# A change to a kernel

A Trainium2 kernel in raw Bass. Each change is traced through the code before it is run; then its result is given, and at the end why.

## The inputs

From the reference program:

~~~python
D_MODEL = 1024
BATCH = 1
SEQ = 256
DEPTH = 2
HEAD_DIM = 64
N_HEADS_A = 4
N_HEADS_B = 4
N_HEADS_C = 4
N_HEADS_D = 4
WA = N_HEADS_A * HEAD_DIM
WB = N_HEADS_B * HEAD_DIM
WC = N_HEADS_C * HEAD_DIM
WD = N_HEADS_D * HEAD_DIM
MIX_WIDTH = WA + WB + WC + WD
DIFF_HALF = HEAD_DIM // 2
Q_BLOCK = 128
MOBA_BLOCK = 256
MOBA_TOPK = 3
DSA_Q_RANK = 128
DSA_KV_RANK = 128
IDX_HEADS = 4
IDX_DIM = 64
DSA_TOPK_MAX = 256
T5_BUCKETS = 32
T5_MAX_DIST = 128
N_BIAS_HEADS = N_HEADS_A + N_HEADS_B + N_HEADS_D
D_FF = 2816
CONV_WIDTH = 3
EPS = 1e-6
NEG = -1e30
SPLIT_SIZES = (WA, WA, WA,
               WB, WB, WB,
               WC, WC, WC, N_HEADS_C, WC,
               DSA_Q_RANK, DSA_KV_RANK, IDX_DIM, IDX_HEADS)
IN_COLS = sum(SPLIT_SIZES)
kernel_name = "hybrid_parallel_heads_diff_moba_fox_dsa_convffn"
_drawn_inputs = setup_inputs
def setup_inputs(seed: int = 0) -> dict:
    key = jax.random.key(seed)
    ks = jax.random.split(key, 20)
    f32 = jnp.float32
    def nrm(k, shape, scale):
        return jax.random.normal(k, shape, f32) * scale
    return {
        "x": nrm(ks[0], (BATCH, SEQ, D_MODEL), 1.0),
        "c": nrm(ks[1], (BATCH, D_MODEL), 1.0),
        "w_ada": nrm(ks[2], (DEPTH, D_MODEL, 6 * D_MODEL), D_MODEL ** -0.5),
        "b_ada": nrm(ks[3], (DEPTH, 6 * D_MODEL), 0.02),
        "norm1_gain": 1.0 + nrm(ks[4], (DEPTH, D_MODEL), 0.02),
        "w_in": nrm(ks[5], (DEPTH, D_MODEL, IN_COLS), D_MODEL ** -0.5),
        "f_bias": 2.0 + nrm(ks[6], (DEPTH, N_HEADS_C), 0.5),
        "diff_lambda": nrm(ks[7], (DEPTH, 4, DIFF_HALF), 0.1),
        "diff_subln_gain": 1.0 + nrm(ks[8], (DEPTH, HEAD_DIM), 0.02),
        "w_dq_up": nrm(ks[9], (DEPTH, DSA_Q_RANK, WD), DSA_Q_RANK ** -0.5),
        "w_didx_q": nrm(ks[10], (DEPTH, DSA_Q_RANK, IDX_HEADS * IDX_DIM), DSA_Q_RANK ** -0.5),
        "w_dkv_up": nrm(ks[11], (DEPTH, DSA_KV_RANK, 2 * WD), DSA_KV_RANK ** -0.5),
        "w_out": nrm(ks[12], (DEPTH, MIX_WIDTH, D_MODEL), MIX_WIDTH ** -0.5),
        "t5_table": nrm(ks[13], (T5_BUCKETS, N_BIAS_HEADS), 0.5),
        "norm2_gain": 1.0 + nrm(ks[14], (DEPTH, D_MODEL), 0.02),
        "w_ffn_up": nrm(ks[15], (DEPTH, D_MODEL, 2 * D_FF), D_MODEL ** -0.5),
        "ffn_conv_w": nrm(ks[16], (DEPTH, CONV_WIDTH, 2 * D_FF), CONV_WIDTH ** -0.5),
        "ffn_conv_b": nrm(ks[17], (DEPTH, 2 * D_FF), 0.02),
        "w_ffn_down": nrm(ks[18], (DEPTH, D_FF, D_MODEL), D_FF ** -0.5),
        "final_gain": 1.0 + nrm(ks[19], (D_MODEL,), 0.02),
    }
def setup_inputs(seed=0):
    import zlib
    import numpy as np
    out = dict(_drawn_inputs(seed))
    spreads = {}
    factors = {'norm1_gain': 4.199,
     'diff_lambda': 3.941,
     'diff_subln_gain': 7.942,
     'norm2_gain': 2.919,
     'ffn_conv_b': 3.515,
     'final_gain': 2.887}
    for name, (base, spread) in spreads.items():
        noise = np.random.default_rng([zlib.crc32(name.encode()), seed]).standard_normal(out[name].shape)
        drawn = base * np.exp(spread * noise) if base else spread * noise
        out[name] = __import__('jax').numpy.asarray(drawn.astype(out[name].dtype))
    for name, factor in factors.items():
        out[name] = (out[name] * factor).astype(out[name].dtype)
    return out
~~~

## The kernel

This version passes the check below. Parts that the changes do not touch are left out, as marked.

~~~python
import math
from contextlib import ExitStack
import concourse.bass as bass
import numpy as np
from concourse import mybir
F32 = mybir.dt.float32
F32R = mybir.dt.float32r
ACT = mybir.ActivationFunctionType
ALU = mybir.AluOpType
AX = mybir.AxisListType
P = 128
EPS = 1e-6
BIG = 1e30
TAKEN = -3e38
D_MODEL, SEQ, DEPTH, D_FF = 1024, 256, 2, 2816
HEAD, HALF, HEADS = 64, 32, 4
GROUP = HEADS * HEAD
KT = D_MODEL // P
TT = SEQ // P
UC = 256
# ... lines 21 to 23 left out
TOPK = min(256, SEQ // 4)
# ... lines 25 to 31 left out
IN_UNITS = [("tail", 512, TAIL - 512), ("tail", 256, 256), ("tail", 0, 256)]
NARROW = TAIL - 512
IN_UNITS += [(what, g, UC) for g in range(3) for what in "qkv"]
NI = len(IN_UNITS)
# ... lines 36 to 42 stand in the diff
V_W0, V_W1 = 128, 128 + 2 * FT
V_W2, V_FIN = 256, 256 + 2 * FT
VROWS = [64 + 2 * FT, 4 * FT, 2 * FT + KT]
def bucket_rows():
    y = np.arange(384)
    dist = SEQ - 1 - y
# ... lines 49 to 58 left out
SETUP_ADA = NA // 3
# ... lines 60 to 74 left out
def direct_units():
    units = [("ada", 0, u) for u in range(SETUP_ADA)]
    for l in range(DEPTH):
        for e in layer_schedule(l):
            if e[0] == "latents":
                units.append(("dsa", l, 0))
            elif e[0] == "pair":
# ... lines 82 to 86 left out
    return units
def layer_schedule(l):
    s = []
# ... lines 90 to 105 stand in the diff
            if m % 4 == 3:
                s.append(("heads", m // 4))
            if m == 7:
                s.append(("subln", 0))
            if m == 9:
# ... lines 111 to 118 stand in the diff
        at[0] += len(scored)
        if scored:
# ... lines 121 to 126 stand in the diff
    s += early[0:1]
    s += [("split_hi", 3), ("latents_norm", 0), ("split_lo", 3), ("unit", 2, 0, 4)]
    s += [("pair_turn",) + e[1:] for e in early[0:1]] + [("pair_turn",) + p for p in gap[0:1]]
    s += early[1:2]
    s += [("unit", 2, 4, KT), ("evac", 2), ("latents", 0)]
# ... lines 132 to 174 stand in the diff
        if i + RAW < NI + NO + 2:
            s.append(("split_lo", i + RAW))
    s.append(("mean", NO - 1))
    return s
def trunk(nc, x, c, w_ada, b_ada, norm1_gain, w_in, f_bias, diff_lambda, diff_subln_gain, w_dq_up,
# ... lines 180 to 186 left out
    with ExitStack() as ctx:
        def sb(name, shape, dt=F32):
            return ctx.enter_context(nc.sbuf_tensor(name, shape, dt))
        def sem(name):
            return ctx.enter_context(nc.semaphore(name))
        bank = [ctx.enter_context(nc.psum_tensor(f"bank{i}", [P, 512], F32)) for i in range(8)]
# ... lines 193 to 196 left out
        xT = sb("xT", [P, KT, SEQ])
        act_hi = sb("act_hi", [P, KT, SEQ], F32R)
        act_lo = sb("act_lo", [P, KT, SEQ], F32R)
        mlp_hi = sb("mlp_hi", [P, 2, SEQ], F32R)
        mlp_lo = sb("mlp_lo", [P, 2, SEQ], F32R)
        qkT = sb("qkT", [P, 4, 2, 2, SEQ])
        qiT = sb("qiT", [P, 2, SEQ])
        kiT = sb("kiT", [P, SEQ])
        v_sb = sb("v_sb", [P, 4, TT, GROUP])
# ... lines 206 to 211 stand in the diff
        mod = sb("mod", [P, DEPTH, 48])
        amp = sb("amp", [P, 2, KT])
        cond = sb("cond", [P, KT, 32])
        ada_row = sb("ada_row", [P, 512])
        ident = sb("ident", [P, P])
# ... lines 217 to 237 left out
        pair = sb("pair", [P, TT, 4, HEAD])
        half = sb("half", [P, 8])
        nrm = sb("nrm", [P, TT * HEADS])
        score = sb("score", [P, 3, P])
# ... lines 242 to 253 stand in the diff
        wide = work[:, 0:KT * SEQ].rearrange("p (k t) -> p k t", k=KT)
        buck = own_bias[0:BUCKETS + 1, 0, :, :].rearrange("p b k -> p (b k)")
        diag = own_bias[0:3 * HEADS, 1, :, :].rearrange("p b k -> p (b k)")
        gate_c = tail[:, :, T_GC:T_GC + GROUP]
        x_tok = heads_out[:, :, :, :].rearrange("p g t n -> p (g t n)").rearrange("p (t n) -> p t n", t=TT)
        rows_in = v_sb[:, 0:3, :, :].rearrange("p g t n -> p (g t n)")[:, 0:DEPTH * 384].rearrange(
            "p (l r n) -> p l r n", l=DEPTH, r=3)
        rstd = bank[7][:, SEQ:2 * SEQ]
        final = v_sb[:, :, :, :].rearrange("p g t n -> p (g t n)").rearrange("p (k t) -> p k t", k=KT)
        raw_in = [sem(f"raw_in{i}") for i in range(RAW)]
# ... lines 264 to 286 left out
        unit_used = sem("unit_used")
# ... lines 288 to 299 left out
        first_half = sem("first_half")
# ... lines 301 to 307 left out
        in_read = sem("in_read")
# ... lines 309 to 326 left out
        own_ready = sem("own_ready")
        low_ready = sem("low_ready")
# ... lines 329 to 335 left out
        idx_acc = sem("idx_acc")
# ... lines 337 to 355 left out
        def unit_no(l, i):
            return PER_LAYER * l + i
        def vector_rows(l, t):
            return 2 * FT if (l, t) == (1, 2) else VROWS[t]
        def wait_raw(eng, n):
            eng.wait_ge(raw_in[n % RAW], 16 * (n // RAW + 1))
# ... lines 362 to 368 left out
        def unit_bank(i):
            return bank[i % 2 if i < NI else i - NI]
# ... lines 371 to 373 left out
            return bank[GAP_BANK.get((l, u), 7)]
        def ada_no(l, u):
# ... lines 376 to 381 stand in the diff
            return bank[4][:, 0:SEQ] if ct == KT - 1 else bank[ct // 2][:, (ct % 2) * SEQ:(ct % 2 + 1) * SEQ]
        def early_tiles(n):
# ... lines 384 to 437 left out
        def _(sp):
# ... lines 439 to 454 left out
            def load_unit(l, i):
                n = unit_no(l, i)
                if n >= RAW:
                    sp.wait_ge(lo_done, n - RAW + 1)
# ... lines 459 to 467 left out
                sp.dma_start(dst, src).then_inc(raw_in[n % RAW], 16)
# ... lines 469 to 551 left out
        def _(pool):
# ... lines 553 to 562 left out
            nc.gpsimd.affine_select(out=upto[:, :], in_=upto[:, :], compare_op=ALU.is_ge, fill=0.0, base=0,
                                    pattern=[[1, SEQ]], channel_multiplier=-1).then_inc(consts, 1)
            def ada_sum(l, u):
# ... lines 566 to 575 left out
                for step in range(1, 3):
# ... lines 577 to 579 left out
                    nc.gpsimd.tensor_tensor(w[:, 0:m], w[:, 0:m], w[:, m:2 * m], ALU.add).then_inc(ada_added, 1)
# ... lines 581 to 583 left out
                nc.gpsimd.tensor_tensor(ada_row[:, half], w[:, 0:UC], w[:, UC:2 * UC], ALU.add).then_inc(ada_summed, 1)
# ... lines 585 to 587 left out
            def sum_squares(n):
                for k in range(1, early_tiles(n)):
# ... lines 590 to 592 left out
                    nc.gpsimd.tensor_tensor(wide[:, 0, :], wide[:, 0, :], wide[:, k, :], ALU.add).then_inc(
# ... lines 594 to 596 left out
            for l in range(DEPTH):
# ... lines 598 to 600 left out
                for e in schedules[l]:
# ... lines 602 to 607 left out
                    elif e[0] == "forget":
                        pool.wait_ge(lf_ready, l + 1)
                        nc.gpsimd.tensor_copy(lf_wide, fz[:, 3, :].unsqueeze(2).to_broadcast([P, TT * HEADS, P])).then_inc(
                            lfw_ready, 1)
                    elif e[0] == "choose" and e[1] == 0:
                        pool.wait_ge(idx_acc, 2 * HEADS * (l + 1))
                        nc.gpsimd.affine_select(out=score[:, 0::2, :], in_=score[:, 0::2, :], compare_op=ALU.is_ge,
                                                fill=-BIG, base=0, pattern=[[0, 2], [-1, P]],
                                                channel_multiplier=1).then_inc(score_masked, 1)
                    elif e[0] == "forget_up":
                        for h in range(HEADS):
                            pool.wait_ge(ck_ready, HEADS * l + h + 1)
                            nc.gpsimd.affine_select(out=own_bias[:, h, 0::2, :], in_=own_bias[:, h, 0::2, :],
# ... lines 621 to 637 stand in the diff
                    for e in mlp_ada(l, j):
                        ada_sum(e[1], e[2])
            sum_squares(2 * DEPTH)
            inverse_root(2 * DEPTH)
        @block.tensor
        def _(pe):
            def product3(dst, lhs, rhs, first, last, check=False):
                (lh, ll), (rh, rl) = lhs, rhs
                pe.matmul(dst, lh, rh, start=first, stop=False, skip_group_check=check)
                pe.matmul(dst, lh, rl, start=False, stop=False, skip_group_check=check)
                return pe.matmul(dst, ll, rh, start=False, stop=last, skip_group_check=check)
# ... lines 649 to 677 left out
            turned = [SETUP_ADA]
# ... lines 679 to 689 left out
            def mean_early(n):
                if n:
                    pe.wait_ge(mod_ready, turned[0])
# ... lines 693 to 714 left out
            def unit_product(l, i, bk, wait_act=None, k0=0, k1=KT):
                n = unit_no(l, i)
                pe.wait_ge(lo_done, n + 1)
                width = unit_width(i) if i < NI else UC
                wh = w_hi[n % RAW][:, 0:KT * width].rearrange("p (k n) -> p k n", k=KT)
                wl = w_lo[n % RAW][:, 0:KT * width].rearrange("p (k n) -> p k n", k=KT)
                if width < P:
                    for k in range(k0, k1):
                        if wait_act is not None:
                            pe.wait_ge(act_lo_ready, wait_act + k + 1)
                        mm = product3(bk[0:width, 0:SEQ], (wh[:, k, :], wl[:, k, :]), (act_hi[:, k, :], act_lo[:, k, :]),
# ... lines 726 to 743 stand in the diff
                pe.wait_ge(lo_done, n + 1)
                wh = w_hi[n % RAW][:, :].rearrange("p (k n) -> p k n", k=KT)
                wl = w_lo[n % RAW][:, :].rearrange("p (k n) -> p k n", k=KT)
# ... lines 747 to 754 stand in the diff
                return pe.transpose(bank[b][:, c0:c0 + n], rows_in[0:n, l, t, :], ident[0:n, 0:n])
            pe.wait_ge(consts, 2)
            pe.wait_ge(c_in, 16)
            pe.transpose(bank[0][:, 0:KT], c_rows[:, :], ident[0:KT, 0:KT]).then_inc(c_turned, 1)
# ... lines 759 to 792 left out
            def scores(l, first):
                for part in range(2):
                    for m in (first, first + 1):
                        g, h, comp = MAPS[m]
                        if part == 0 and m < 2:
# ... lines 798 to 803 stand in the diff
                        if part == 0:
                            pe.matmul(bank[2 + m % 2][:, 0:P], q[:, 0:P], k[:, 0:P], start=True, stop=True)
# ... lines 806 to 808 left out
            for l in range(DEPTH):
# ... lines 810 to 812 left out
                for e in schedules[l]:
                    st, i = e[0], e[1]
                    if st == "unit":
                        if 2 <= i < NI + 2:
                            pe.wait_ge(in_read, NI * l + i - 1)
                        elif i >= NI + 2:
                            pe.wait_ge(low_ready, 2 * NM * (l + 1))
# ... lines 820 to 825 left out
                        if e[3] == KT:
                            mm.then_inc(unit_used, 1)
# ... lines 828 to 834 left out
                    elif st == "narrow":
                        pe.wait_ge(in_read, NI * l + 1)
# ... lines 837 to 851 left out
                    elif st == "latents_up":
                        pe.wait_ge(latT_read, 2 * l + 2)
                        pe.wait_ge(mod_ready, turned[0])
# ... lines 855 to 877 left out
                    elif st == "forget_up":
                        pe.wait_ge(lf_ready, l + 1)
                        pe.wait_ge(mod_ready, turned[0])
# ... lines 881 to 895 left out
                    elif st == "probs":
# ... lines 897 to 901 left out
                        pe.wait_ge(exp_ready, 2 * (NM * l + i) + 2)
                        for b in range(3):
                            mm = pe.transpose(bank[4 + n % 2][:, b * P:(b + 1) * P], soft[i % 3][:, b, :], ident[:, :])
                        mm.then_inc(t_ready, 1)
                    elif st == "values":
                        g, h, comp = MAPS[i]
                        slot, quad = i % 4, i // 4
# ... lines 909 to 914 stand in the diff
                        pe.matmul(o[:, 0, slot, :], pt[:, 0, :], v[:, 0, :], start=True, stop=True)
                        pe.matmul(o[:, 1, slot, :], pt[:, 1, :], v[:, 0, :], start=True, stop=False)
                        pe.matmul(o[:, 1, slot, :], pt[:, 2, :], v[:, 1, :], start=False, stop=True).then_inc(
                            pv_ready, 1)
                    elif st == "turn":
                        n = turn_no[("turn", i, 0)]
                        wait_turned(pe, l, n - 2)
                        pe.wait_ge(group_ready, 4 * l + i + 1)
# ... lines 923 to 929 stand in the diff
                        for which in range(2):
                            mm = unit_product(l, NI + NO + which, bank[which], None if which else KT * (norm + 1),
                                              k, k + 1)
                            if k == KT - 1:
                                mm.then_inc(unit_used, 1)
                def up(j, which):
                    pe.wait_ge(conv_read, 2 * (STEPS * l + j - 1) + which + 1)
                    unit_product(l, NI + NO + 3 * j - 1 + which, bank[which]).then_inc(unit_used, 1)
                def down_product(j):
# ... lines 939 to 942 left out
                    wh = w_hi[n % RAW][:, :].rearrange("p (f n) -> p f n", f=2)
                    wl = w_lo[n % RAW][:, :].rearrange("p (f n) -> p f n", f=2)
# ... lines 945 to 951 left out
                    mm.then_inc(unit_used, 1)
# ... lines 953 to 955 left out
                for j in range(1, STEPS):
# ... lines 957 to 961 left out
                    if j == 1:
                        pe.wait_ge(mod_ready, turned[0])
# ... lines 964 to 977 left out
        def _(act):
            def split_hi(n, width=UC):
                wait_raw(act, n)
                if n >= RAW:
                    act.wait_ge(unit_used, n - RAW + 1)
# ... lines 983 to 1003 left out
            def modulated(n, l, shift):
                for k in range(KT):
                    act.wait_ge(scaled, KT * n + k + 1)
                    nc.scalar.activation(act_hi[:, k, :], wide[:, k, :], ACT.Identity,
                                         bias=mod[:, l, shift + k:shift + k + 1]).then_inc(act_hi_ready, 1)
# ... lines 1009 to 1030 left out
            for l in range(DEPTH):
# ... lines 1032 to 1035 left out
                for e in schedules[l]:
# ... lines 1037 to 1045 left out
                    elif st == "evac":
                        kind, g, width = IN_UNITS[i]
                        act.wait_ge(unit_used, unit_no(l, i) + 1)
                        src = bank[i % 2][:, 0:2 * width].rearrange("p (t n) -> p t n", t=2)
                        if width < P:
                            nc.scalar.activation(narrow, bank[i % 2][0:width, 0:SEQ], ACT.Copy).then_inc(in_read, 1)
                        elif kind == "tail":
                            nc.scalar.activation(tail[:, :, g:g + width], src, ACT.Copy).then_inc(in_read, 1)
                        elif kind == "v":
                            nc.scalar.activation(v_sb[:, g, :, :], src, ACT.Copy).then_inc(in_read, 1)
                        else:
                            nc.scalar.activation(qkT[:, g, "qk".index(kind), :, :], src, ACT.Copy,
                                                 scale=-SCALE[g] if kind == "q" else 1.0).then_inc(in_read, 1)
# ... lines 1059 to 1062 left out
                    elif st == "latents":
# ... lines 1064 to 1066 left out
                        nc.scalar.activation(kiT[:, :], bank[4][:, 0:SEQ], ACT.Copy).then_inc(latT_read, 1)
                    elif st == "latents_up":
# ... lines 1069 to 1077 left out
                        nc.scalar.activation(v_sb[:, 3, :, :], two(5), ACT.Copy).then_inc(up_read, 1)
                    elif st == "forget":
# ... lines 1080 to 1084 left out
                        nc.scalar.activation(fz[:, 1, :], fz[:, 1, :], ACT.Ln, bias=one[:, :]).then_inc(fe_ready, 1)
                    elif st == "index":
                        for h in (i,):
                            act.wait_ge(s_ready, SC * l + h + 1)
                            if h >= 2:
                                act.wait_ge(idx_acc, 2 * (HEADS * l + h - 1))
                            nc.scalar.activation(relu[h % 2], bank[2 + h % 2][:, 0:384].rearrange("p (b k) -> p b k", b=3),
                                                 ACT.Relu).then_inc(idx_relu, 1)
                    elif st == "forget_up":
# ... lines 1094 to 1100 left out
                        for h in range(HEADS):
                            ck = bank[4 + h // 2][:, (h % 2) * SEQ:(h % 2 + 1) * SEQ]
                            nc.scalar.activation(own_bias[:, h, 0, :], ck[:, 0:P], ACT.Identity, bias=ncq[:, h:h + 1])
                            nc.scalar.activation(own_bias[:, h, 1:3, :], ck.rearrange("p (b k) -> p b k", b=2),
                                                 ACT.Identity, bias=ncq[:, HEADS + h:HEADS + h + 1]).then_inc(ck_ready, 1)
                    elif st == "softmax":
                        m = NM * l + i
                        dst = soft[i % 3]
                        for t, part in ((0, dst[:, 0, :]), (1, dst[:, 1:3, :])):
                            act.wait_ge(low_ready, 2 * m + t + 1)
# ... lines 1111 to 1113 left out
                    elif st == "probs":
                        n = turn_no[("probs", i)]
                        if n % 2 == 0:
                            act.wait_ge(t_ready, NT * l + n + 1)
                            if i >= 3:
                                act.wait_ge(pv_ready, NM * l + i - 2)
                            nc.scalar.activation(probT[i % 3], bank[4][:, 0:384].rearrange("p (b q) -> p b q", b=3),
                                                 ACT.Copy).then_inc(pt_act, 1)
# ... lines 1122 to 1129 stand in the diff
                        square(2 * l + 1, 2 * i)
                        square(2 * l + 1, 2 * i + 1)
                first = unit_no(l, NI + NO)
                modulated(2 * l + 1, l, 3 * KT)
                take_rows(*GAP_PAIRS[2 * l + 1][0])
                def last_tap(j, which):
                    o = which if j == 0 else 3 * j - 1 + which
                    act.wait_ge(unit_used, first + o + 1)
                    if j > 0:
                        act.wait_ge(prod_done, STEPS * l + j)
                    for f in range(2):
                        ch = which * FT + 2 * j + f
                        nc.scalar.activation(conv[:, which, f, :], bank[which][:, f * SEQ:(f + 1) * SEQ], ACT.Identity,
                                             scale=vec[:, l, V_W2 + ch:V_W2 + ch + 1],
                                             bias=vec[:, l, V_CB + ch:V_CB + ch + 1]).then_inc(tap_ready, 1)
                for j in range(STEPS):
# ... lines 1146 to 1157 left out
                    if j > 0:
                        act.wait_ge(unit_used, first + 3 * j + 2)
                    nc.scalar.activation(mlp_hi[:, :, :], prod, ACT.Copy).then_inc(mlp_hi_ready, 1)
# ... lines 1161 to 1173 left out
        def _(dve):
# ... lines 1175 to 1179 left out
            def split_lo(n, width=UC):
# ... lines 1181 to 1184 left out
            def take_mean(n):
                dve.wait_ge(ms_ready, n + 1)
                nc.vector.tensor_scalar(root[:, :], bank[7][:, 0:TT], EPS, None, ALU.add).then_inc(ms_inv, 1)
            def modulated(n, l, which):
                dve.wait_ge(rstd_ready, n + 1)
                shift = 3 * KT * which
                def low_half(k):
                    dve.wait_ge(act_hi_ready, KT * n + k + 1)
                    nc.vector.scalar_tensor_tensor(act_lo[:, k, :], wide[:, k, :], mod[:, l, shift + k:shift + k + 1],
                                                   act_hi[:, k, :].bitcast(F32), ALU.add, ALU.subtract).then_inc(
# ... lines 1195 to 1201 left out
            def residual(l, gate, kt, src):
                nc.vector.scalar_tensor_tensor(xT[:, kt, :], src, mod[:, l, gate * KT + kt:gate * KT + kt + 1],
                                               xT[:, kt, :], ALU.mult, ALU.add).then_inc(x_new, 1)
            def take_mod(l, u):
# ... lines 1206 to 1208 left out
                nc.vector.tensor_reduce(mod[:, l, s], pair_bank(l, u)[:, :].rearrange("p (c g r) -> p c g r", g=4, r=32)[:, :, :, 0],
                                        AX.X, ALU.add).then_inc(mod_ready, 2)
                dve.wait_ge(mod_ready, n)
                nc.vector.tensor_tensor(mod[:, l, s], mod[:, l, s], vec[:, l, V_BADA + 2 * u:V_BADA + 2 * u + 4],
                                        ALU.add).then_inc(mod_done, 1)
            def take_columns(l, u, n):
                dve.wait_ge(ada_turned, ada_no(l, u + n))
                nc.vector.tensor_tensor(mod[:, l, 2 * u:2 * (u + n)], bank[7][:, 0:2 * n],
                                        vec[:, l, V_BADA + 2 * u:V_BADA + 2 * (u + n)], ALU.add).then_inc(mod_ready, n)
# ... lines 1218 to 1234 left out
            nc.vector.tensor_reduce(lam_ex[:, :], lam_pr[:, :, :], AX.X, ALU.add).then_inc(lam_sem, 1)
# ... lines 1236 to 1250 left out
            for l in range(DEPTH):
# ... lines 1252 to 1256 left out
                for e in schedules[l]:
# ... lines 1258 to 1262 left out
                    elif st == "latents_norm":
                        dve.wait_ge(in_read, NI * l + 2)
# ... lines 1265 to 1282 left out
                    elif st == "forget":
                        dve.wait_ge(in_read, NI * l + 3)
# ... lines 1285 to 1292 left out
                    elif st == "index":
                        for h in (i,):
                            dve.wait_ge(idx_relu, HEADS * l + h + 1)
                            if h:
                                dve.wait_ge(idx_acc, 2 * (HEADS * l + h))
                            for t, b in ((0, slice(0, 1)), (1, slice(1, 3))):
                                w = tail[:, t, T_WIDX + h:T_WIDX + h + 1]
                                if h == 0:
                                    nc.vector.tensor_scalar(score[:, b, :], relu[0][:, b, :], w, None,
                                                            ALU.mult).then_inc(idx_acc, 1)
                                else:
                                    nc.vector.scalar_tensor_tensor(score[:, b, :], relu[h % 2][:, b, :], w,
                                                                   score[:, b, :], ALU.mult, ALU.add).then_inc(idx_acc, 1)
                    elif st == "choose":
                        if i == 0:
                            dve.wait_ge(score_masked, l + 1)
                        for b in (slice(0, 1), slice(1, 3)):
                            part = score[:, b, :].rearrange("p b k -> p (b k)")
                            own(nc.vector.max(top8[:, :], part))
                            own(nc.vector.match_replace(part, top8[:, :], part, TAKEN))
                        if i == TOPK // 8 - 1:
                            nc.vector.tensor_scalar(score[:, :, :], score[:, :, :], TAKEN / 2, BIG, ALU.is_gt,
                                                    ALU.mult).then_inc(chosen, 1)
                    elif st == "softmax":
                        g, h, comp = MAPS[i]
                        dve.wait_ge(s_ready, SC * l + HEADS + i + 1)
                        if g < 2:
                            if l == 0 and i == 0:
                                dve.wait_ge(bias_in, 16 * (P // REPEAT))
                            b = bias[:, 4 * g + h, :]
# ... lines 1323 to 1332 stand in the diff
                                                       ALU.min, low[:, i % 3, 0:1]).then_inc(low_ready, 1)
                        nc.vector.tensor_tensor_reduce(soft[i % 3][:, 1:3, :], s[:, 1:3, :], biases[1], 1.0, 3e38,
                                                       ALU.add, ALU.min, low[:, i % 3, 1:2]).then_inc(low_ready, 1)
                    elif st == "probs":
                        n = turn_no[("probs", i)]
                        if n % 2:
                            dve.wait_ge(t_ready, NT * l + n + 1)
                            if i >= 3:
                                dve.wait_ge(pv_ready, NM * l + i - 2)
                            nc.vector.tensor_copy(probT[i % 3], bank[5][:, 0:384].rearrange("p (b q) -> p b q", b=3)).then_inc(
                                pt_dve, 1)
                    elif st == "heads":
                        own(nc.vector.reciprocal(rinv[:, :, :], rsum[:, i % 2, :, :]))
# ... lines 1346 to 1352 stand in the diff
                        if i < 2:
                            dve.wait_ge(o_read, 5 * l + i + 1)
                            for t in range(TT):
                                last = nc.vector.scalar_tensor_tensor(
                                    heads_out[:, 0, t, i * P:(i + 1) * P].rearrange("p (h d) -> p h d", h=2),
                                    pair[:, t, 1::2, :], nlam[:, l:l + 1], pair[:, t, 0::2, :], ALU.mult, ALU.add)
# ... lines 1359 to 1366 left out
                    elif st == "subln":
# ... lines 1368 to 1371 left out
                        own(nc.vector.tensor_scalar(nrm[:, :], nrm[:, :], 1.0 / HEAD, EPS, ALU.mult, ALU.add))
                        nc.vector.reciprocal(nrm[:, :], nrm[:, :]).then_inc(sub_ss, 1)
                    elif st == "subln_end":
                        dve.wait_ge(sub_root, l + 1)
                        a_heads = heads_out[:, 0, :, :].rearrange("p t (h d) -> p (t h) d", h=HEADS)
                        own(nc.vector.tensor_tensor(a_heads, a_heads, nrm[:, :].unsqueeze(2).to_broadcast(
                            [P, TT * HEADS, HEAD]), ALU.mult))
                        nc.vector.tensor_tensor(a_heads, a_heads, gain64[:, l, :].unsqueeze(1).to_broadcast(
                            [P, TT * HEADS, HEAD]), ALU.mult).then_inc(group_ready, 1)
# ... lines 1381 to 1389 stand in the diff
                            wait_mod(NA * l + PAIR_TO)
                            amplitudes(l, 1)
                        if i == NO - 1:
                            dve.wait_ge(first_half, l + 1)
                            residual(l, 2, 2 * i, out_part_of(2 * i))
                        dve.wait_ge(unit_used, unit_no(l, NI + i) + 1)
                        if i < NO - 1:
# ... lines 1397 to 1437 left out
                for k in range(KT):
                    if k < KT - 1:
                        dve.wait_ge(down_ready, 4 * l + (1, 1, 2, 2, 3, 3, 4)[k])
                    else:
                        dve.wait_ge(unit_used, unit_no(l + 1, 0))
# ... lines 1443 to 1455 left out
def kernel(**inputs):
# ... lines 1457 to 1464 left out
    args = [nc.dram_tensor(n, a.shape, mybir.dt.from_np(a.dtype), kind="ExternalInput").ap() for n, a in arrays.items()]
    args.append(nc.dram_tensor("out_0", (1, SEQ, D_MODEL), F32, kind="ExternalOutput").ap())
# ... lines 1467 to 1469 left out
~~~

## The check

Each version is built for the chip and then run in the instruction-level simulator with its race detector on. The run must end, and the outputs must be finite and agree with the reference within bounds. A version can fail by a data race, a semaphore race, a deadlock, NaN or inf, wrong values, a read of memory that it has not written, or a refusal by the build. The simulator fills memory that was never written with NaN and refuses most reads of bytes that still belong to an earlier tile.

## Change 1, to the kernel above

~~~diff
--- before.py
+++ after.py
@@ -36,7 +36,9 @@
 NO = D_MODEL // UC
 PER_LAYER = NI + NO + 3 * STEPS
 RAW = 3
-MAPS = [(0, h, c) for h in range(4) for c in range(2)] + [(g, h, 0) for g in (1, 2, 3) for h in range(4)]
+MAPS = [(0, h, c) for h in range(4) for c in range(2)] + [(g, h, 0) for g in (1, 3, 2) for h in range(4)]
+TURNS = [0, 1, 3, 2]
+OUT_K = [k for g in TURNS for k in (2 * g, 2 * g + 1)]
 NM = len(MAPS)
 SCALE = [HALF ** -0.5, HEAD ** -0.5, HEAD ** -0.5, HEAD ** -0.5]
 V_BADA, V_N1, V_N2, V_CB = 0, 48, 56, 64
@@ -90,16 +92,9 @@
     pairs = [("pair", l, u) for u in range(PAIR_FROM[l], PAIR_TO, 2)]
     early, late = (pairs[:2], pairs[2:]) if l == 0 else ([], pairs)
     gap = GAP_PAIRS.get(2 * l, [])
-    turning = []
     choose = [("choose", r) for r in range(TOPK // 8)]
     scored, turned = [], []
     at = [0]
-    def next_pair():
-        turning.append(late.pop(0))
-        s.append(turning[0])
-    def turn_pair():
-        if turning:
-            s.append(("pair_turn",) + turning.pop()[1:])
     def values(ms):
         for m in ms:
             s.append(("values", m))
@@ -111,8 +106,7 @@
                 s.append(("subln_end", 0))
     def maps(n):
         nonlocal scored, turned
-        for m in scored:
-            s.append(("probs", m))
+        s.extend(("probs", m) for m in scored)
         values(turned)
         turned = scored
         scored = list(range(at[0], min(at[0] + n, NM)))
@@ -121,6 +115,14 @@
             s.append(("scores", scored[0]))
         for m in scored:
             s.append(("softmax", m))
+    def split(i):
+        s.extend([("split_hi", i), ("split_lo", i)])
+    def choice():
+        s.append(choose.pop(0))
+    def pair():
+        s.append(late[0])
+    def pair_turn():
+        s.append(("pair_turn",) + late.pop(0)[1:])
     for k in range(KT):
         s += [("unit", 0, k, k + 1), ("unit", 1, k, k + 1)]
     s += [("evac", 0), ("evac", 1), ("narrow", 0)]
@@ -132,43 +134,81 @@
     s += [("pair_turn",) + e[1:] for e in early[1:2]] + [("pair_turn",) + p for p in gap[1:2]]
     s += [("split_hi", 4), ("split_lo", 4)]
     s += [("split_hi", 5), ("split_lo", 5), ("forget", 0)]
-    for i in range(3, NI):
+    def first_half(i):
         s.append(("unit", i, 0, KT // 2))
-        turn_pair()
-        s += [("unit", i, KT // 2, KT), ("evac", i)]
-        if i in (5, 7, 9, 11):
-            next_pair()
-        if i == 3:
-            s.append(("latents_up", 0))
-        if i == 4:
-            s += [("forget_up", 0), ("index", 0), ("index", 1)]
-        if i == 5:
-            s += [("index", 2), ("index", 3)]
-        s.append(("split_hi", i + RAW))
-        if i >= 5:
-            maps(2)
-        if i != NI - 1:
-            s.append(("split_lo", i + RAW))
-        if i >= 5:
-            s += choose[:2 if i in (6, 7) else 1]
-            choose = choose[2 if i in (6, 7) else 1:]
+    def second_half(i):
+        s.extend([("unit", i, KT // 2, KT), ("evac", i)])
+    s += [("unit", 3, 0, KT), ("evac", 3), ("latents_up", 0)]
+    split(6)
+    first_half(4)
+    s += [("index", 0), ("index", 1)]
+    second_half(4)
+    s += [("forget_up", 0), ("index", 2), ("index", 3)]
+    split(7)
+    maps(2)
+    first_half(5)
+    choice()
+    second_half(5)
+    s.append(("split_hi", 8))
+    maps(2)
+    s.append(("split_lo", 8))
+    choice()
+    first_half(6)
+    pair()
+    choice()
+    second_half(6)
+    s.append(("split_hi", 9))
+    maps(2)
+    s.append(("split_lo", 9))
+    choice()
+    first_half(7)
+    pair_turn()
+    maps(2)
+    choice()
+    second_half(7)
+    s.append(("split_hi", 10))
+    maps(2)
+    s.append(("split_lo", 10))
+    choice()
+    first_half(8)
+    pair()
+    choice()
+    second_half(8)
+    s.append(("split_hi", 11))
+    maps(2)
+    s.append(("split_lo", 11))
+    choice()
+    first_half(9)
+    pair_turn()
+    second_half(9)
+    s.append(("split_hi", NI))
+    maps(2)
+    s.append(("split_lo", NI))
+    pair()
+    first_half(10)
+    maps(2)
+    second_half(10)
+    s.append(("split_hi", NI + 1))
+    pair_turn()
+    maps(2)
+    s.append(("split_lo", NI + 1))
+    first_half(11)
     s.append(("turn", 0))
     maps(2)
-    s.append(("split_lo", NI + 2))
-    s.append(("unit", NI, 0, 2))
-    turn_pair()
-    s.append(("turn", 1))
-    maps(2)
-    s += [("unit", NI, 2, 4), ("unit", NI + 1, 0, 4)]
-    maps(2)
-    s += [("turn", 2), ("unit", NI + 2, 0, 4)]
-    maps(0)
-    s += [("unit", NI, 4, 6)]
-    maps(0)
-    s += [("unit", NI + 1, 4, 6), ("turn", 3), ("unit", NI + 2, 4, 6)]
-    assert not late and not turning
-    for i in range(NI, NI + NO):
-        s.append(("unit", i, 6 if i < NI + 3 else 0, KT))
+    second_half(11)
+    s += [("split_hi", NI + 2), ("unit", NI, 0, 2), ("turn", 1)]
+    s += [("probs", m) for m in scored]
+    s += [("split_lo", NI + 2), ("unit", NI + 1, 0, 2), ("turn", 2)]
+    values(turned)
+    s.append(("unit", NI, 2, 4))
+    values(scored)
+    pair()
+    s += [("unit", NI + 1, 2, 4), ("unit", NI, 4, 6)]
+    pair_turn()
+    s += [("turn", 3), ("unit", NI + 1, 4, 6), ("unit", NI + 2, 0, 3)]
+    assert not late and not choose and at[0] == NM
+    for i, k0 in ((NI, 6), (NI + 1, 6), (NI + 2, 3), (NI + 3, 0)):
+        s.append(("unit", i, k0, KT))
         if i + RAW < NI + NO + 2:
             s.append(("split_hi", i + RAW))
         s.append(("resid", i - NI))
@@ -206,6 +246,7 @@
         tail = sb("tail", [P, TT, TAIL])
         bias = sb("bias", [P, 3 * HEADS, SEQ])
         own_bias = sb("own_bias", [P, HEADS, 3, P])
+        chosen_bias = sb("chosen_bias", [P, HEADS, 3, P])
         work = sb("work", [P, 6 * 384])
         heads_out = sb("heads_out", [P, 4, TT, GROUP])
         vec = sb("vec", [P, DEPTH, 384])
@@ -242,12 +283,13 @@
         toeplitz = nc.dram_tensor("toeplitz", (3 * HEADS, REPEAT, 384), F32, kind="Internal").ap()
         soft = [work[:, 384 * i:384 * i + 384].rearrange("p (b k) -> p b k", b=3) for i in range(3)]
         probT = [work[:, 1152 + 384 * i:1536 + 384 * i].rearrange("p (b q) -> p b q", b=3) for i in range(3)]
-        relu = [work[:, 384 * i:384 * i + 384].rearrange("p (b k) -> p b k", b=3) for i in range(2)]
-        latT = work[:, 0:512].rearrange("p (w t) -> p w t", w=2)
+        heads_flat = heads_out[:, :, :, :].rearrange("p g t n -> p (g t n)")
+        relu = [heads_flat[:, 512 + 384 * i:896 + 384 * i].rearrange("p (b k) -> p b k", b=3) for i in range(2)]
+        latT = heads_flat[:, 0:512].rearrange("p (w t) -> p w t", w=2)
         narrow = work[0:NARROW, 768:768 + SEQ]
         ki_twice = work[:, 1664:1920].rearrange("p (t a d) -> p t a d", t=TT, a=2)
         latn = work[:, 1152:1664].rearrange("p (t w d) -> p t w d", t=TT, w=2)
-        lf_wide = work[:, 1024:2048].rearrange("p (c q) -> p c q", c=TT * HEADS)
+        lf_wide = v_sb[:, 1:3, :, :].rearrange("p g t n -> p (g t n)").rearrange("p (c q) -> p c q", c=TT * HEADS)
         conv = work[:, 0:1024].rearrange("p (w f t) -> p w f t", w=2, f=2)
         silu = work[:, 1024:1536].rearrange("p (f t) -> p f t", f=2)
         prod = work[:, 1536:2048].rearrange("p (f t) -> p f t", f=2)
@@ -376,6 +418,11 @@
             return NA * l + u
         def unit_width(i):
             return IN_UNITS[i][2] if i < NI else UC
+        def heads_act(k):
+            return (mlp_hi[:, k, :], mlp_lo[:, k, :]) if k < 2 else (act_hi[:, k, :], act_lo[:, k, :])
+        def turn_into(n):
+            s = slice(2 * TURNS[n], 2 * TURNS[n] + 2)
+            return (mlp_hi[:, :, :], mlp_lo[:, :, :]) if n == 0 else (act_hi[:, s, :], act_lo[:, s, :])
         def down_part(ct):
             return bank[2][:, 0:SEQ] if ct == KT - 1 else bank[3 + ct // 2][:, (ct % 2) * SEQ:(ct % 2 + 1) * SEQ]
         def out_part_of(ct):
@@ -621,17 +668,16 @@
                                                     compare_op=ALU.is_ge, fill=BIG, base=0,
                                                     pattern=[[0, 2], [-1, P]], channel_multiplier=1).then_inc(
                                 own_ready, 1)
-                    elif e[0] == "softmax" and MAPS[e[1]][0] == 2:
-                        h = MAPS[e[1]][1]
+                    elif e[0] == "choose" and e[1] == TOPK // 8 - 1:
                         pool.wait_ge(chosen, l + 1)
-                        if l == 0 and h == 0:
+                        if l == 0:
                             pool.wait_ge(bias_in, 16 * (P // REPEAT))
-                        pool.wait_ge(low_ready, 2 * (NM * l + e[1]) + 2)
-                        nc.gpsimd.tensor_tensor(own_bias[:, h, 0, :], score[:, 0, :], bias[:, 2 * HEADS + h, P:2 * P],
-                                                ALU.add)
-                        nc.gpsimd.tensor_tensor(own_bias[:, h, 1:3, :], score[:, 1:3, :],
-                                                bias[:, 2 * HEADS + h, :].rearrange("p (b k) -> p b k", b=2),
-                                                ALU.add).then_inc(own_ready, 1)
+                        for h in range(HEADS):
+                            nc.gpsimd.tensor_tensor(chosen_bias[:, h, 0, :], score[:, 0, :],
+                                                    bias[:, 2 * HEADS + h, P:2 * P], ALU.add)
+                            nc.gpsimd.tensor_tensor(chosen_bias[:, h, 1:3, :], score[:, 1:3, :],
+                                                    bias[:, 2 * HEADS + h, :].rearrange("p (b k) -> p b k", b=2),
+                                                    ALU.add).then_inc(own_ready, 1)
                 sum_squares(2 * l + 1)
                 inverse_root(2 * l + 1)
                 for j in range(STEPS):
@@ -726,18 +772,21 @@
                                       k == 0, k == KT - 1)
                     return mm
                 token_rows = i < NI and IN_UNITS[i][0] in ("tail", "v")
-                for k in range(k0, k1):
+                out = NI <= i < NI + NO
+                for at in range(k0, k1):
+                    k = OUT_K[at] if out else at
+                    hi, lo = heads_act(k) if out else (act_hi[:, k, :], act_lo[:, k, :])
                     for t in range(2):
                         if wait_act is not None and t == 0:
                             pe.wait_ge(act_lo_ready, wait_act + k + 1)
                         s = slice(t * P, (t + 1) * P)
                         if token_rows:
                             mm = product3(bk[:, t * width:(t + 1) * width],
-                                          (act_hi[:, k, s], act_lo[:, k, s]), (wh[:, k, :], wl[:, k, :]),
-                                          k == 0 and t == 0, k == KT - 1, True)
+                                          (hi[:, s], lo[:, s]), (wh[:, k, :], wl[:, k, :]),
+                                          at == 0 and t == 0, at == KT - 1, True)
                         else:
-                            mm = product3(bk[:, t * SEQ:(t + 1) * SEQ], (wh[:, k, s], wl[:, k, s]),
-                                          (act_hi[:, k, :], act_lo[:, k, :]), k == 0 and t == 0, k == KT - 1, True)
+                            mm = product3(bk[:, t * SEQ:(t + 1) * SEQ], (wh[:, k, s], wl[:, k, s]), (hi, lo),
+                                          at == 0 and t == 0, at == KT - 1, True)
                 return mm
             def last_out_unit(l):
                 n = unit_no(l, NI + NO - 1)
@@ -747,8 +796,7 @@
                 for b, c in ((3, 0), (4, 1)):
                     s = slice(c * P, (c + 1) * P)
                     for k in range(KT):
-                        mm = product3(bank[b][:, 0:SEQ], (wh[:, k, s], wl[:, k, s]), (act_hi[:, k, :], act_lo[:, k, :]),
-                                      k == 0, k == KT - 1)
+                        mm = product3(bank[b][:, 0:SEQ], (wh[:, k, s], wl[:, k, s]), heads_act(k), k == 0, k == KT - 1)
                     mm.then_inc(unit_used if c else first_half, 1)
             def turn_rows(b, c0, l, t):
                 n = vector_rows(l, t)
@@ -798,6 +846,8 @@
                             pe.wait_ge(idx_relu, HEADS * l + HEADS - 1 + m)
                         elif part == 0:
                             pe.wait_ge(low_ready, 2 * (NM * l + m - 2) + 2)
+                        if part == 0 and g < 3:
+                            pe.wait_ge(in_read, NI * l + 3 * g + 5)
                         p0, width = ((h % 2) * HEAD + comp * HALF, HALF) if g == 0 else ((h % 2) * HEAD, HEAD)
                         q = qkT[p0:p0 + width, g, 0, h // 2, :]
                         k = qkT[p0:p0 + width, g, 1, h // 2, :]
@@ -909,6 +959,8 @@
                         wait_turned(pe, l, turn_no[("probs", i)])
                         if slot == 0 and quad > 0:
                             pe.wait_ge(o_read, 5 * l + quad)
+                        if g < 3:
+                            pe.wait_ge(in_read, NI * l + 3 * g + 6)
                         pt = probT[i % 3]
                         o = bank[6][:, :].rearrange("p (t s d) -> p t s d", t=TT, s=4)
                         v = v_sb[:, g, :, h * HEAD:(h + 1) * HEAD]
@@ -923,7 +975,7 @@
                         for w in range(2):
                             for t in range(TT):
                                 mm = pe.transpose(bank[4 + n % 2][:, w * SEQ + t * P:w * SEQ + (t + 1) * P],
-                                                  heads_out[:, i, t, w * P:(w + 1) * P], ident[:, :])
+                                                  heads_out[:, TURNS[i], t, w * P:(w + 1) * P], ident[:, :])
                         mm.then_inc(t_ready, 1)
                 def up_first():
                     for k in range(KT):
@@ -1122,8 +1174,9 @@
                     elif st == "turn":
                         n = turn_no[("turn", i, 0)]
                         act.wait_ge(t_ready, NT * l + n + 1)
-                        act.wait_ge(unit_used, unit_no(l, NI))
-                        nc.scalar.activation(act_hi[:, 2 * i:2 * i + 2, :],
+                        if i:
+                            act.wait_ge(unit_used, unit_no(l, NI))
+                        nc.scalar.activation(turn_into(i)[0],
                                              bank[4 + n % 2][:, :].rearrange("p (w t) -> p w t", w=2),
                                              ACT.Copy).then_inc(turn_hi, 1)
                     elif st == "resid":
@@ -1323,10 +1376,9 @@
                             biases = b[:, P:2 * P], b.rearrange("p (b k) -> p b k", b=2)
                         else:
                             dve.wait_ge(own_ready, 8 * l + 4 * (g - 2) + h + 1)
-                            biases = own_bias[:, h, 0, :], own_bias[:, h, 1:3, :]
-                        if i < 3:
-                            dve.wait_ge(idx_acc, 2 * HEADS * (l + 1))
-                        else:
+                            kept = own_bias if g == 2 else chosen_bias
+                            biases = kept[:, h, 0, :], kept[:, h, 1:3, :]
+                        if i >= 3:
                             dve.wait_ge(t_ready, NT * l + turn_no[("probs", i - 3)] + 1)
                         s = bank[2 + i % 2][:, 0:384].rearrange("p (b k) -> p b k", b=3)
                         nc.vector.tensor_tensor_reduce(soft[i % 3][:, 0, :], s[:, 0, :], biases[0], 1.0, 3e38, ALU.add,
@@ -1346,7 +1398,7 @@
                         dve.wait_ge(pv_ready, NM * l + 4 * i + 4)
                         o = bank[6][:, :].rearrange("p (t s d) -> p t s d", t=TT, s=4)
                         r = rinv[:, :, :].unsqueeze(3).to_broadcast([P, TT, 4, HEAD])
-                        g = max(i - 1, 0)
+                        g = MAPS[4 * i][0]
                         dst = pair[:, :, :, :] if i < 2 else heads_out[:, g, :, :].rearrange("p t (s d) -> p t s d", s=4)
                         ins = nc.vector.tensor_tensor(dst, o, r, ALU.mult)
                         ins.then_inc(o_read, 1)
@@ -1381,9 +1433,9 @@
                     elif st == "turn":
                         n = turn_no[("turn", i, 0)]
                         dve.wait_ge(turn_hi, 4 * l + i + 1)
-                        nc.vector.tensor_tensor(act_lo[:, 2 * i:2 * i + 2, :],
+                        nc.vector.tensor_tensor(turn_into(i)[1],
                                                 bank[4 + n % 2][:, :].rearrange("p (w t) -> p w t", w=2),
-                                                act_hi[:, 2 * i:2 * i + 2, :].bitcast(F32),
+                                                turn_into(i)[0].bitcast(F32),
                                                 ALU.subtract).then_inc(turn_lo, 1)
                     elif st == "resid":
                         if i == 0:
~~~

### Trace

1. Hunks in order.
- `MAPS` takes groups 1, 3, 2; `TURNS` and `OUT_K` are new.
- `layer_schedule` is rewritten by hand: units, splits, maps, choices, pairs and turns.
- `chosen_bias` is added, 4·3·128·4 = 6144 bytes per partition.
- `relu` and `latT` move into `heads_out`, and `lf_wide` moves into `v_sb[:, 1:3]`.
- `heads_act` and `turn_into` put turn 0 in `mlp_hi`/`mlp_lo`.
- Pool fills `chosen_bias` at the last choose.
- `unit_product` and `last_out_unit` use the new operands.
- PE gains `in_read` waits in `scores` and `values`.
- ACT and DVE turns change destination; DVE softmax drops its `idx_acc` wait; `heads` takes g from `MAPS`.

2. Schedule counts. `maps(2)` stands ten times: before unit 5, splits 8 and 9, inside unit 7, splits 10, 11 and NI, inside unit 10, before `split_lo` NI+1, and after turn 0. That is 20 maps, and NM = 8 + 12 = 20. `TOPK` = 64 gives 8 chooses, and `choice()` stands 8 times. `pair()` and `pair_turn()` stand four times each, matching the four of `i in (5, 7, 9, 11)`. The assertion holds.

3. Are q and k present before their scores? Evac i brings `in_read` to NI·l+i+1. The k unit of group g is 4+3g, so the count is 3g+5, as waited; v is 5+3g, so 3g+6. Could these waits deadlock? Call 1 (map 0) follows evac 4. Call 5 (maps 8, 9, g=1) follows evac 7. Call 9 (16, 17, g=2) follows evac 10. Values 0 fall in call 3, after evac 5; values 8 in call 7, after evac 8; values 16 follow evac 11. Every wait has its producer earlier in the common order.

4. Group 3 bias. Choose 7 comes after call 6, and map 12 is scored in call 7. `forget_up` gives `own_ready` 8l+1..4 and Pool then gives 8l+5..8. DVE waits `8 * l + 4 * (g - 2) + h + 1`, so g=3, h=0 needs 8l+5 and g=2 needs 8l+1. Both are met whatever order they are consumed in. The Pool block drops its `low_ready` wait, but it no longer overwrites `own_bias`. In layer 1 it writes `chosen_bias` after `chosen` 2, which DVE raises after its layer 0 softmaxes; ACT passed the last `low_ready` before rewriting `own_bias`. `score` is rewritten in layer 1 only after DVE passed `own_ready` 8. `bias_in` is still waited on.

5. `relu` and `latT` in `heads_out`. latT is elements 0..511 (group 0); relu is 512..1279 (groups 1 and part of 2). The first heads write to group 0 is at `heads` 0, after `pv_ready`, which PE raises after reading latT. relu is last read by DVE at index 3, before heads on the same engine and behind `pv_ready`. In layer 1 the old contents were read by the PE turns, completed before the units that gate the new latents. `x_tok` was transposed earlier still.

6. The removed `idx_acc` wait protected `soft` against `relu` sharing `work`. With relu gone, soft 0..1151 meets only `narrow` (768..1023), which PE read before the scores that raise `s_ready`, and `wide`, whose ACT and DVE readers precede the units. The wait's reason has left with the alias.

7. `lf_wide` covers `v_sb` elements 512..1535. V1 and v2 arrive at evac 8 and 11; PE reads lf_wide at `forget_up`, and ACT evacuates that product before those evacs. `rows_in` covers 0..767, so layer 1's rows 1 and 2 overlap 512..767. Are they turned before `forget`? The row-turn calls are in lines left out; setup turns would complete before unit 2, whose evac (`in_read` NI·l+3) gates forget. No printed line contradicts that.

8. Turn numbers: probs 0..15 are n=0..15, turn 0 is 16, probs 16/17 are 17/18, turn 1 is 19, probs 18/19 are 20/21, turns 2/3 are 22/23, so NT=24. Is there a cycle at the tail? DVE at probs 19 (n odd) waits `pv_ready` NM·l+17, which is values 16. PE meanwhile runs unit NI+1 0..2 and turn 2; these need group_ready 4l+3 (heads 3, in call 10) and the evacuation of n=20, which is ACT's and needs only values 15. Values 16 need `o_read` 5l+4, probs 16 and evac 11, all earlier. PE gets there and DVE continues. `split_lo` NI+2, queued behind probs 19, is needed by unit NI+2, later.

9. Ready order: `group_ready` rises for group 0 (after values 9), 1 (values 11), 3 (values 15), 2 (values 19), and TURNS is 0, 1, 3, 2. `g = MAPS[4 * i][0]` gives 3 for heads 3 and 2 for heads 4. Is the forget gate keyed by g or by i? That is in lines 1359 to 1366, left out; if by i the values would be wrong.

10. Out units. OUT_K = 0,1,2,3,6,7,4,5. `(NI,0,2)` needs turn 0, `(NI,2,4)` turn 1, `(NI,4,6)` turn 2, and the rest turn 3; weight row and activation row share k. `(NI+2,0,3)` uses k 0..2, after `(NI+1,4,6)` has already needed three turns. Start is at==0 and t==0 only, once per bank, so the clearing of the whole bank that the Trainium skill's PSUM page describes for `first_mm` happens before any column is accumulated. Banks 0 and 1 are guarded by `in_read` i−1, and bank 2 by all `low_ready`.

11. `mlp_hi` at turn 0 without the `unit_used` wait: in-projection units read `act_hi`, not mlp. Earlier down products precede on PE, behind `t_ready`. For the FFN, ACT writes `mlp_hi` only after `last_tap` has waited for up units later than the out units, and `mlp_lo` follows `mlp_hi_ready`. Turns 1..3 still wait for all NI units before overwriting `act_hi`.

12. `forget_up` now follows index 0 and 1. ck banks 4 and 5 are read by ACT before its softmax 0, and PE probs 0 wait `exp_ready`, so reuse is closed. PE index waits for `qiT` and banks 2/3 are in lines left out; they cannot be judged. Scores 0 and 1 wait `idx_relu` 3 and 4, matching relu 2 and 3.

13. Splits: split n follows unit n−3 each time (6 after 3, 14 after 11), so `unit_used` and `lo_done` can be met. SP's order of pair loads is unseen, but pair order is unchanged. Space: the visible tensors total roughly 185 KiB with three raw, hi and lo weight buffers, under the 208 KiB usable that the Trainium skill's SBUF page gives; the other buffers in lines left out are not counted.

14. Weighing: no fault follows from the printed lines. The riskiest new access is turn 0 writing mlp while other readers may live; `last_tap`'s `unit_used` wait and `t_ready` close it. What remains open is unseen: the gate's key, the index waits, and the rows under `lf_wide`. The forecast is that the version will pass.

Verdict before the run: it passes the check (chance of passing: 79 in 100).

### Result

The version passed the check. It also gave the right result on a Trainium2 chip.

## Why change 1 passed

A near version failed with a data race:

~~~text
RaceCondition: Single-core race (core 0)
READ(qkT) without proper synchronization with prior op WRITE(qkT) which is Activation instruction #92, but this READ is only synchronized with Activation instructions through #91.
Prior Instruction I-7113 : ACT Activation wait:S[unit_used]>=8 out=[dt.float32@qkT_set+1536:[[4096, 128], [1, 512]]] in=[dt.float32@bank1_set:[[512, 128], [1, 512]], 0, 1, 0] func=ActivationFunctionType.Copy  update:S[in_read]++1
[cut]
~~~

From that version to this one:

~~~diff
--- before.py
+++ after.py
@@ -847,4 +847,6 @@
                         elif part == 0:
                             pe.wait_ge(low_ready, 2 * (NM * l + m - 2) + 2)
+                        if part == 0 and g < 3:
+                            pe.wait_ge(in_read, NI * l + 3 * g + 5)
                         p0, width = ((h % 2) * HEAD + comp * HALF, HALF) if g == 0 else ((h % 2) * HEAD, HEAD)
                         q = qkT[p0:p0 + width, g, 0, h // 2, :]
@@ -958,4 +960,6 @@
                         if slot == 0 and quad > 0:
                             pe.wait_ge(o_read, 5 * l + quad)
+                        if g < 3:
+                            pe.wait_ge(in_read, NI * l + 3 * g + 6)
                         pt = probT[i % 3]
                         o = bank[6][:, :].rearrange("p (t s d) -> p t s d", t=TT, s=4)
~~~

The weak place is PE reading `qkT` in `scores`. The new schedule calls `maps(2)` for maps 8 and 9 straight after `second_half(7)`, whose `evac` writes group 1's k. PE's newest evacuation wait there is unit 7's own, `in_read` 6 in layer 0. In the kernel before the change, those scores came after unit 9, whose wait `NI * l + i - 1` is 8 and covered evac 7.

The new line `pe.wait_ge(in_read, NI * l + 3 * g + 5)` gives 8 for g = 1. The near version lacks it. Its message names the write: `qkT_set+1536` is group 1, k (1024 + 512), from `bank1`, `wait:S[unit_used]>=8`, which is unit 7. The reader is not printed; likely it is scores 8, synchronized only through Activation #91 while the write is #92. Maps 16 and 17 also follow evac 10 (threshold 11, unit 10 waits 9), but behind `pair_turn`, where PE waits on `ada_rows`, which ACT raises after evac 10; not run separately.

The rule comes from the message: a read needs a synchronisation that reaches its writer. Position in a common schedule gives none across engines, which the Trainium skill's architecture page also says of its independent engines. The `3 * g + 6` wait in `values` is not tested by this message. In the printed order, ACT's turn copies or unit NI+1's wait seem to cover those reads already.

The trace in hindsight. The forecast was right. Step 3 decided it: the counts 3g+5 and 3g+6 are correct and each producer comes earlier. It did not say which older wait had been lost.

Step 6 is false in "meets only `narrow` (768..1023)": `conv` covers 0..1023 and `silu` starts at 1024, so both overlap `soft` as well.

Step 14 named turn 0's write of mlp as riskiest; the near run shows that the `qkT` reads were the place that broke.

Steps 7 (row turns before `forget`), 9 (the gate's key), 12 (index waits) and 13 (the hi and lo buffers in the 185 KiB) rested on left-out lines. The pass, with the right result on the chip, settles the gate's key and the space; it gives no sign of trouble in the others.

To carry over. When a hand-written schedule moves a cross-engine read earlier relative to later units, check which wait used to cover the producer's write, and that a synchronisation that reaches that write still stands before the read.
